# A change to a kernel

A Trainium2 kernel in Tile for eight cores. Each change is traced through the code before it is run; then its result is given, and at the end why.

## The inputs

From the reference program:

~~~python
D_MODEL = 1024
BATCH = 1
SEQ = 512
DEPTH = 1
HEAD_DIM = 64
N_MIX_HEADS = D_MODEL // HEAD_DIM
HEADS_PER_MIXER = N_MIX_HEADS // 4
GROUP_WIDTH = HEADS_PER_MIXER * HEAD_DIM
Q_BLOCK = 128
MOBA_BLOCK = 256
MOBA_TOPK = 3
MLA_Q_RANK = D_MODEL // 4
MLA_KV_RANK = D_MODEL // 8
MLA_NOPE = HEAD_DIM
MLA_ROPE = HEAD_DIM // 2
MLA_V = HEAD_DIM
ROPE_THETA = 10000.0
DILATED_BRANCHES = ((128, 1), (512, 4), (2048, 16))
SWA_WINDOW = 128
SWA_KV_HEADS = 2
SWA_KV_WIDTH = SWA_KV_HEADS * HEAD_DIM
D_FF = 4 * D_MODEL
EPS = 1e-6
NEG = -1e30
COL_WIDTHS = (GROUP_WIDTH, GROUP_WIDTH, GROUP_WIDTH,
              MLA_Q_RANK, MLA_KV_RANK, MLA_ROPE,
              GROUP_WIDTH, GROUP_WIDTH, GROUP_WIDTH,
              GROUP_WIDTH, SWA_KV_WIDTH, SWA_KV_WIDTH)
IN_COLS = sum(COL_WIDTHS)
kernel_name = "hybrid_parallel_moba_mla_dilated_swa"
_drawn_inputs = setup_float32
def setup_float32(seed: int = 0) -> dict:
    key = jax.random.key(0)
    ks = jax.random.split(key, 24)
    f = jnp.float32
    H = HEADS_PER_MIXER
    w = lambda k, shape, fan_in: jax.random.normal(k, shape, f) * (fan_in ** -0.5)
    g = lambda k, shape: 1.0 + 0.02 * jax.random.normal(k, shape, f)
    return {
        "x": jax.random.normal(ks[0], (BATCH, SEQ, D_MODEL), f),
        "attn_norm_g": g(ks[1], (DEPTH, D_MODEL)),
        "w_in": w(ks[2], (DEPTH, D_MODEL, IN_COLS), D_MODEL),
        "moba_q_g": g(ks[3], (DEPTH, HEAD_DIM)),
        "moba_k_g": g(ks[4], (DEPTH, HEAD_DIM)),
        "mla_qlat_g": g(ks[5], (DEPTH, MLA_Q_RANK)),
        "mla_kvlat_g": g(ks[6], (DEPTH, MLA_KV_RANK)),
        "mla_w_uq": w(ks[7], (DEPTH, MLA_Q_RANK, H * (MLA_NOPE + MLA_ROPE)), MLA_Q_RANK),
        "mla_w_ukv": w(ks[8], (DEPTH, MLA_KV_RANK, H * (MLA_NOPE + MLA_V)), MLA_KV_RANK),
        "mla_q_g": g(ks[9], (DEPTH, MLA_NOPE + MLA_ROPE)),
        "mla_k_g": g(ks[10], (DEPTH, MLA_NOPE + MLA_ROPE)),
        "dil_q_g": g(ks[11], (DEPTH, HEAD_DIM)),
        "dil_k_g": g(ks[12], (DEPTH, HEAD_DIM)),
        "swa_q_g": g(ks[13], (DEPTH, HEAD_DIM)),
        "swa_k_g": g(ks[14], (DEPTH, HEAD_DIM)),
        "swa_sinks": 0.5 * jax.random.normal(ks[15], (DEPTH, H), f),
        "group_out_g": g(ks[16], (DEPTH, 4, GROUP_WIDTH)),
        "w_o": w(ks[17], (DEPTH, D_MODEL, D_MODEL), D_MODEL),
        "mlp_norm_g": g(ks[18], (DEPTH, D_MODEL)),
        "w_up": w(ks[19], (DEPTH, D_MODEL, D_FF), D_MODEL),
        "w_down": w(ks[20], (DEPTH, D_FF, D_MODEL), D_FF),
    }
def setup_float32(seed=0):
    import zlib
    import numpy as np
    out = dict(_drawn_inputs(seed))
    spreads = {}
    factors = {'moba_q_g': 8.0,
     'moba_k_g': 8.0,
     'mla_qlat_g': 7.415,
     'mla_kvlat_g': 4.609,
     'mla_q_g': 6.94,
     'mla_k_g': 7.186,
     'dil_q_g': 8.0,
     'dil_k_g': 8.0,
     'swa_q_g': 8.0,
     'swa_k_g': 8.0,
     'swa_sinks': 8.0,
     'group_out_g': 3.773,
     'mlp_norm_g': 3.826}
    for name, (base, spread) in spreads.items():
        noise = np.random.default_rng([zlib.crc32(name.encode()), seed]).standard_normal(out[name].shape)
        drawn = base * np.exp(spread * noise) if base else spread * noise
        out[name] = __import__('jax').numpy.asarray(drawn.astype(out[name].dtype))
    for name, factor in factors.items():
        out[name] = (out[name] * factor).astype(out[name].dtype)
    return out
def setup_inputs():
    return {k: jnp.asarray(v).astype(jnp.bfloat16) for k, v in setup_float32(0).items()}
~~~

## The kernel

This version passes the check below.

~~~python
import numpy as np
import ml_dtypes
from contextlib import ExitStack
from concourse import mybir, bass
BF = mybir.dt.bfloat16
F16 = mybir.dt.float16
F32 = mybir.dt.float32
I32 = mybir.dt.int32
ACT = mybir.ActivationFunctionType
ALU = mybir.AluOpType
AXL = mybir.AxisListType
G8 = [list(range(8))]
EPS = 1e-6
NEG = -1e30
bf16 = ml_dtypes.bfloat16
def input_shard_spec():
    ab = ("core_a", "core_b")
    al = ("core_a", "core_b", "hbm")
    return {
        "mla_w_uq": (None, None, ab),
        "mla_w_ukv": (None, None, ab),
        "swa_sinks": (None, ab),
        "w_up": (None, None, al),
        "w_down": (None, al, None),
    }
def _consts():
    idx = np.arange(1, 13, dtype=np.float32).reshape(4, 3)
    slopes = np.exp2(-8.0 * idx / 12).astype(np.float32)
    i = np.arange(128)
    pos = np.arange(512).astype(np.float32)
    q, k = i[:, None], i[None, :]
    tri = np.where(k <= q, 0.0, NEG)
    prev = np.where(k > q, 0.0, NEG)
    dil = np.zeros((128, 512))
    for d in range(4):
        rel = q - k + d * 128
        c = ((rel <= 128) * 1 + (rel % 4 == 0) * 1 + (rel % 16 == 0) * 1) * (rel >= 0)
        dil[:, (3 - d) * 128:(4 - d) * 128] = np.where(c > 0, np.log(np.maximum(c, 1)), NEG)
    inv = 1.0 / (10000.0 ** (np.arange(0, 32, 2, dtype=np.float32) / 32))
    ang = pos[None, :] * inv[:, None]
    c, s = np.cos(ang), np.sin(ang)
    cs = np.concatenate([c, c, -s, s], 0).astype(np.float32)
    al = np.zeros((4, 9, 512), np.float32)
    ks = np.zeros((4, 6, 513), np.float32)
    qs = np.ones((4, 6, 512), np.float32)
    for h in range(4):
        for m in range(3):
            v = (slopes[h, m] * pos).astype(np.float32)
            for j in range(3):
                hi = v.astype(np.float16).astype(np.float32)
                al[h, m * 3 + j] = hi
                v = v - hi
        ks[h, 0:3, 0:512] = qs[h, 3:6] = al[h, 6:9]
        ks[h, 3:6, 512] = 1
    p = np.arange(128)
    g = (p[:, None] % 32 == p[None, :] % 32) * 1.0
    sel = np.zeros((128, 4, 64))
    for t in range(4):
        sel[p, t, t * 16 + p % 16] = 1
    dup = np.zeros((128, 128))
    for r in range(64):
        dup[64 + r, r % 32] = dup[64 + r, 32 + r % 32] = 1
    am = np.concatenate([prev, tri, dup[:, 0:64]], 1)
    bm = np.concatenate([tri, dil], 1)
    gl = np.concatenate([g, sel.reshape(128, 256)], 1)
    return (np.eye(128).astype(bf16), am.astype(bf16), bm.astype(bf16), gl.astype(bf16),
            cs, al[:, 0:6].astype(np.float16), ks.astype(np.float16), qs.astype(np.float16))
def kernel(tc, ins, outs):
    nc = tc.nc
    out = outs[0][0]
    id_d, am_d, bm_d, gl_d, cs_d, al_d, ks_d, qs_d = [
        nc.inline_tensor(a, name="kc%d" % i) for i, a in enumerate(_consts())]
    x = ins["x"][0]
    w_in = ins["w_in"][0].rearrange("(k p) c -> p k c", p=128)
    with ExitStack() as st_:
        st_.enter_context(tc.manual_schedule())
        sb = st_.enter_context(tc.sbuf_pool(name="sb", bufs=1))
        wk = st_.enter_context(tc.sbuf_pool(name="wk", bufs=2))
        ps = st_.enter_context(tc.psum_pool(name="ps", bufs=1))
        dma = nc.sync.dma_start
        pdma = nc.gpsimd.dma_start
        identt = sb.tile([128, 128], BF, name="ident")
        nc.scalar.dma_start(out=identt[:], in_=id_d[:, :])
        ident = identt[:]
        xb = sb.tile([128, 4, 1024], BF, name="xb")
        grA = sb.tile([8, 128], BF, name="grA")
        nc.scalar.dma_start(out=grA[:], in_=ins["attn_norm_g"][0].rearrange("(k p) -> k p", p=128))
        grK = sb.tile([3, 128], BF, name="grK")
        grR = sb.tile([3, 128], BF, name="grR")
        grM = sb.tile([2, 128], BF, name="grM")
        sk = sb.tile([65, 1], BF, name="sk")
        grL = sb.tile([16, 128], BF, name="grL")
        pdma(out=grK[0:1, :], in_=ins["mla_kvlat_g"][:, :])
        pdma(out=grK[1:3, :], in_=ins["mla_qlat_g"][0].rearrange("(k p) -> k p", p=128))
        for m, nm in enumerate(("moba", "dil", "swa")):
            pdma(out=grR[m:m + 1, 0:64], in_=ins[nm + "_q_g"][:, :])
            pdma(out=grR[m:m + 1, 64:128], in_=ins[nm + "_k_g"][:, :])
        pdma(out=grM[0:1, 0:96], in_=ins["mla_q_g"][:, :])
        pdma(out=grM[1:2, 0:96], in_=ins["mla_k_g"][:, :])
        wl = sb.tile([128, 8, 448], BF, name="wl")
        dma(out=wl[:, 0:4, 0:416], in_=w_in[:, 0:4, 768:1184])
        ones = sb.tile([128, 128], BF, name="ones")
        nc.vector.memset(ones[:], 1.0)
        ones = ones[:]
        pid = nc.partition_id()
        h = pid // 2
        b = pid % 2
        xo = sb.tile([64, 1024], BF, name="xo")
        dma(out=xo[:], in_=x.rearrange("(t r a) c -> r t a c", t=4, r=8)[bass.ds(pid, 1)][0])
        dma(out=wl[:, 4:8, 0:416], in_=w_in[:, 4:8, 768:1184])
        for i in range(4):
            dma(out=xb[:, i, :], in_=x[i * 128:(i + 1) * 128, :])
        nc.scalar.preload_act_table_set("natural_log_exp_and_others")
        epsc = sb.tile([128, 1], F32, name="epsc")
        nc.vector.memset(epsc[:], EPS)
        bd64 = sb.tile([128, 128], BF, name="bd64")
        nc.vector.memset(bd64[:], 0.0)
        nc.vector.memset(bd64[0:64, 0:64], 1 / 64)
        nc.vector.memset(bd64[64:128, 64:128], 1 / 64)
        ones96 = sb.tile([128, 128], BF, name="ones96")
        nc.vector.memset(ones96[:], 0.0)
        nc.vector.memset(ones96[0:96], 1.0)
        o96s = sb.tile([96, 128], BF, name="o96s")
        nc.vector.memset(o96s[:], 1 / 96)
        latSi = sb.tile([128, 4, 32], I32, name="latS")
        latS = latSi[:].bitcast(F16)
        nc.vector.memset(latSi[0:64, 3, :], 0)
        kT = [sb.tile([70, 513], F16, name="kT%d" % m) for m in range(2)]
        qT = [sb.tile([70, 512], F16, name="qT%d" % m) for m in range(2)]
        for m in range(2):
            nc.vector.memset(qT[m][64:67], 1.0)
        nc.vector.memset(kT[0][0:64, 512:513], 0.0)
        def gains(dst, n, *rows):
            pg_ = ps.tile([128, 16], BF, name="pgf", tag="st", bufs=1)
            o = 0
            for r, k in rows:
                nc.tensor.transpose(pg_[:, o:o + k], r, ident[0:k, 0:k])
                o += k
            nc.vector.tensor_copy(dst, pg_[:, 0:n])
        def dummies(n):
            pw = ps.tile([128, 512], F32, name="pw", tag="mm", bufs=3)
            for _ in range(n):
                nc.tensor.matmul(pw[:, 0:128], ones, ones, start=True, stop=True)
        gal = sb.tile([128, 11], F32, name="gal")
        ga, glt = gal[:, 0:8], gal[:, 8:11]
        xg = sb.tile([128, 8, 4, 128], F16, name="xg")
        rx = sb.tile([128, 4], F32, name="rx")
        def row_d3():
            d3s.clear()
            d3 = sb.tile([3, 512], BF, name="d3")
            nc.gpsimd.tensor_copy(d3[:].rearrange("p (t r a) -> p t r a", t=4, r=8), latAi[:].bitcast(BF)[0:3, :, 3, :].rearrange("p r (t a) -> p t r a", t=4))
            d3s.append(d3)
            return d3
        def row_rx(d3):
            prx = ps.tile([128, 4], F32, name="prx", tag="o", bufs=2)
            for i in range(4):
                nc.tensor.matmul(prx[:, i:i + 1], d3[:, i * 128:(i + 1) * 128], ones[0:3, 0:1], start=True, stop=True)
            lnx = sb.tile([128, 4], F32, name="lnx")
            nc.scalar.activation(lnx[:], prx[:], ACT.Ln)
            nc.scalar.activation(rx[:], lnx[:], ACT.Exp, scale=-0.5)
        e3 = sb.tile([3, 128], BF, name="e3")
        nc.vector.memset(e3[:], EPS)
        def x_T(i, tag="tp", bufs=2):
            tp = ps.tile([128, 8, 128], BF, name="tp", tag=tag, bufs=bufs)
            for k in range(8):
                nc.tensor.transpose(tp[:, k, :], xb[:, i, k * 128:(k + 1) * 128], ident)
            return tp
        def x_ev(i, tp, lo=0, hi=8):
            nc.vector.tensor_tensor(xg[:, lo:hi, i, :], tp[:, lo:hi, :], ga[:, lo:hi].unsqueeze(2).to_broadcast([128, hi - lo, 128]), ALU.mult)
        def x_ev_act(i, tp):
            for k in range(8):
                nc.scalar.activation(xg[:, k, i, :], tp[:, k, :], ACT.Copy, scale=ga[:, k:k + 1])
        xk = lambda k: xg[:, k].rearrange("p b c -> p (b c)")
        soi = sb.tile([128, 4, 66], I32, name="soi")
        so = soi[:].bitcast(BF)
        soq = soi[:].bitcast(F32)[:, :, 64:66]
        wo = sb.tile([128, 2, 4, 1024], BF, name="wo")
        wu = sb.tile([128, 8, 512], BF, name="wu")
        wd = sb.tile([128, 4, 1024], BF, name="wd")
        gls = sb.tile([128, 384], BF, name="gls")
        def late_loads():
            dma(out=gls[:], in_=gl_d[:, :])
            wod = ins["w_o"][0].rearrange("(m2 bb h d) c -> m2 bb d h c", m2=2, bb=2, h=4)
            for bb in range(2):
                for m2 in range(2):
                    dma(out=wo[m2 * 64:(m2 + 1) * 64, bb], in_=wod[m2, bb])
            dma(out=wu[:], in_=ins["w_up"][0].rearrange("(k p) c -> p k c", p=128))
            dma(out=wd[:], in_=ins["w_down"][0].rearrange("(k p) c -> p k c", p=128))
        def rsq(dst, src, bias=None):
            ln = wk.tile([128, 512], F32, name="ln")
            if bias is None:
                nc.scalar.activation(ln[:], src, ACT.Ln)
            else:
                nc.scalar.activation(ln[:], src, ACT.Ln, bias=bias)
            nc.scalar.activation(dst, ln[:], ACT.Exp, scale=-0.5)
        def qk_block(pqk, w, i):
            for k in range(8):
                nc.tensor.matmul(pqk[:, i * 128:(i + 1) * 128], w[:, k, :], xg[:, k, i, :], start=(k == 0), stop=(k == 7))
        def qk_pass(w, gq, gk, qT, kT, pqk=None):
            if pqk is None:
                pqk = ps.tile([128, 512], F32, name="pqk", tag="mm", bufs=3)
                for k in range(8):
                    nc.tensor.matmul(pqk[:], w[:, k, :], xk(k), start=(k == 0), stop=(k == 7))
                yield
            sqm = wk.tile([128, 512], BF, name="sq", tag="sq", bufs=3)
            nc.scalar.activation(sqm[:], pqk[:], ACT.Square)
            yield
            st = ps.tile([128, 512], F32, name="st", tag="st", bufs=1)
            nc.tensor.matmul(st[:], e3[:], d3s[0][:], start=True, stop=False)
            nc.tensor.matmul(st[:], bd64[:], sqm[:], start=False, stop=True)
            ri = wk.tile([128, 512], F32, name="rinv", tag="rinv")
            rsq(ri[:], st[:])
            yield
            nc.vector.scalar_tensor_tensor(kT[0:64, 0:512], pqk[64:128], gk, ri[64:128], ALU.mult, ALU.mult)
            nc.vector.scalar_tensor_tensor(qT[0:64], pqk[0:64], gq, ri[0:64], ALU.mult, ALU.mult)
            yield
        d3s = []
        def v_block(pv, wv, i):
            for k in range(8):
                nc.tensor.matmul(pv[:, i, :], xg[:, k, i, :], wv(k), start=(k == 0), stop=(k == 7))
        def v_rows(vt, wv):
            pv = ps.tile([128, 4, 64], F32, name="pv", tag="o", bufs=2)
            for i in range(4):
                v_block(pv, wv, i)
            v_ev(vt, pv)
        def v_ev(vt, pv):
            nc.vector.tensor_tensor(vt, pv[:], rx[:].unsqueeze(2).to_broadcast([128, 4, 64]), ALU.mult)
        def unit(m, t, qT, kT, vt, lo, mask, sink=False, rq=None):
            n = (t + 1 - lo) * 128
            e = n + sink
            S = ps.tile([128, 512], F32, name="S", tag="mm", bufs=3)
            qs = qT[:, t * 128:(t + 1) * 128]
            d = max(n - mask.shape[-1], 0)
            if d:
                nc.tensor.matmul(S[:, 0:d], qs, kT[:, lo * 128:lo * 128 + d], start=True, stop=True)
            nc.tensor.matmul(S[:, d:n], qs, kT[:, lo * 128 + d:(t + 1) * 128], start=True, stop=False)
            nc.tensor.matmul(S[:, d:n], ident, mask[:, mask.shape[-1] - (n - d):], start=False, stop=True)
            if sink:
                nc.tensor.matmul(S[:, n:e], qs, kT[:, 512:513], start=True, stop=True)
            yield
            nm = wk.tile([128, 1], F32, name="nm", bufs=4)
            nc.vector.tensor_reduce(nm[:], S[:, 0:e], AXL.X, ALU.max, negate=True)
            if rq is not None:
                nc.vector.tensor_tensor(nm[:], nm[:], rq[:, t:t + 1], ALU.mult)
            P = wk.tile([128, 512], BF, name="P", bufs=3)
            l = wk.tile([128, 1], F32, name="l", bufs=4)
            if rq is not None:
                nc.scalar.activation(P[:, 0:e], S[:, 0:e], ACT.Exp, bias=nm[:], scale=rq[:, t:t + 1], accum_out=l[:])
            else:
                nc.scalar.activation(P[:, 0:e], S[:, 0:e], ACT.Exp, bias=nm[:], accum_out=l[:])
            yield
            pt = ps.tile([128, 4, 128], BF, name="pt", tag="tp", bufs=2)
            nb = n // 128
            for j in range(nb):
                nc.tensor.transpose(pt[:, j, :], P[:, j * 128:(j + 1) * 128], ident)
            PT = wk.tile([128, 4, 128], BF, name="PT", bufs=3)
            nc.vector.tensor_copy(PT[:, 0:nb, :], pt[:, 0:nb, :])
            rl = wk.tile([128, 1], F32, name="rl", bufs=4)
            nc.vector.reciprocal(rl[:], l[:])
            yield
            po = ps.tile([128, 64], F32, name="po", tag="o", bufs=2)
            for j in range(nb):
                nc.tensor.matmul(po[:], PT[:, j, :], vt(lo + j), start=(j == 0), stop=(j == nb - 1))
            ov = so[:, t, m * 64:(m + 1) * 64]
            nc.scalar.activation(ov, po[:], ACT.Copy, scale=rl[:])
            yield
            j2 = wk.tile([128, 64], BF, name="j2")
            nc.vector.scalar_tensor_tensor(j2[:], ov, 1.0, ov, ALU.mult, ALU.mult, accum_out=soq[:, t, m:m + 1])
            yield
        def pipeline(units):
            live = []
            units = list(units)
            while units or live:
                if units:
                    live.insert(0, units.pop(0))
                for u in list(live):
                    if next(u, "end") == "end":
                        live.remove(u)
        def role_a():
            wq = sb.tile([128, 8, 128], BF, name="wqA")
            dma(out=wq[:, :, 0:64], in_=w_in[:, :, bass.ds(h * 64 + 1952, 64)])
            dma(out=wq[:, :, 64:128], in_=w_in[:, :, bass.ds((h // 2) * 64 + 2208, 64)])
            wuq = sb.tile([128, 2, 128], BF, name="wuq")
            dma(out=wuq[:, :, 0:96], in_=ins["mla_w_uq"][0].rearrange("(k p) c -> p k c", p=128))
            wukv = sb.tile([128, 128], BF, name="wukv")
            dma(out=wukv[:], in_=ins["mla_w_ukv"][0])
            cs = sb.tile([128, 512], F32, name="cs")
            dma(out=cs[64:128], in_=cs_d[:, :])
            am = sb.tile([128, 320], BF, name="am")
            wv = sb.tile([128, 8, 64], BF, name="wvA")
            dma(out=am[:], in_=am_d[:, :])
            dma(out=kT[0][64:70, :], in_=ks_d[bass.ds(h, 1)][0])
            dma(out=qT[0][64:70, :], in_=qs_d[bass.ds(h, 1)][0])
            dma(out=sk[64:65, :], in_=ins["swa_sinks"][0:1, :])
            nc.gpsimd.memset(wv[0:1, 0, 0:1], 0.0)
            dma(out=wv[:], in_=w_in[:, :, bass.ds((h // 2) * 64 + 2336, 64)])
            tri, prevtri, dup = am[:, 128:256], am[:, 0:256], am[:, 256:320]
            nc.gpsimd.tensor_copy(grM[:, 96:112], grM[:, 80:96])
            nc.gpsimd.tensor_copy(grM[:, 112:128], grM[:, 64:80])
            nc.gpsimd.tensor_copy(wuq[:, :, 96:112], wuq[:, :, 80:96])
            nc.gpsimd.tensor_copy(wuq[:, :, 112:128], wuq[:, :, 64:80])
            gr = sb.tile([128, 5], F32, name="gr")
            gains(gr[:], 5, (grM[:], 2), (grR[:], 3))
            gs = sb.tile([128, 2], F32, name="gsA")
            nc.gpsimd.tensor_scalar(gs[0:64, 1:2], gr[0:64, 4:5], 0.125, None, ALU.mult)
            nc.gpsimd.tensor_scalar(gs[:, 0:1], gr[:, 0:1], float(96 ** -0.5), None, ALU.mult)
            gk1 = sb.tile([128, 1], F32, name="gk1")
            nc.gpsimd.memset(gk1[64:128], 1.0)
            nc.gpsimd.tensor_copy(gk1[0:64], gr[0:64, 1:2])
            csg = sb.tile([128, 512], F32, name="csg")
            nc.gpsimd.tensor_copy(kT[0][64:65, 512:513], sk[64:65, :])
            pqk = ps.tile([128, 512], F32, name="pqk", tag="mm", bufs=3)
            nc.vector.tensor_scalar(csg[64:128], cs[64:128], gr[64:128, 1:2], None, ALU.mult)
            for i in range(4):
                qk_block(pqk, wq, i)
            lat = lambda c, lo=0, hi=128: latA[lo:hi, :, c, :].rearrange("p r (t a) -> p t r a", t=4)
            o4 = lambda ap: ap.rearrange("p (t r a) -> p t r a", t=4, r=8)
            kvn = sb.tile([128, 512], F16, name="kvn")
            sqk = wk.tile([128, 512], BF, name="sq", tag="sq", bufs=3)
            d3 = row_d3()
            nc.gpsimd.tensor_copy(o4(kvn[:]), lat(0))
            gate()
            late_loads()
            pn = ps.tile([128, 512], F32, name="pn", tag="mm", bufs=3)
            nc.tensor.matmul(o4(pn[0:64, :]), wukv[:, 0:64], lat(0), start=True, stop=True)
            pq = ps.tile([128, 512], F32, name="pq", tag="mm", bufs=3)
            for j in range(2):
                nc.tensor.matmul(o4(pq[:]), wuq[:, j, :], lat(1 + j), start=(j == 0), stop=(j == 1))
            krc = sb.tile([128, 512], F16, name="krc")
            nc.vector.tensor_tensor(o4(krc[64:128]), lat(3, 64), o4(csg[64:128]), ALU.mult)
            nc.vector.tensor_tensor(o4(sqk[64:96]), lat(3, 64, 96), lat(3, 64, 96), ALU.mult)
            nc.tensor.matmul(pn[64:128, :], dup[64:128, :], krc[64:128], start=True, stop=True)
            nc.scalar.activation(sqk[0:64], pn[0:64], ACT.Square)
            sqq = wk.tile([128, 512], BF, name="sq", tag="sq", bufs=3)
            nc.scalar.activation(sqq[:], pq[:], ACT.Square, scale=float(96 ** -0.5))
            st = ps.tile([128, 512], F32, name="st", tag="st", bufs=1)
            nc.tensor.matmul(st[:], o96s[0:96], sqk[0:96], start=True, stop=True)
            prq = ps.tile([128, 4], F32, name="prq", tag="o", bufs=2)
            for i in range(4):
                nc.tensor.matmul(prq[:, i:i + 1], sqq[:, i * 128:(i + 1) * 128], ones96[:, 0:1], start=True, stop=True)
            rk = wk.tile([128, 512], F32, name="rinv", tag="rinv")
            rsq(rk[:], st[:], bias=epsc[:])
            qTm = sb.tile([128, 512], F16, name="qTm")
            nc.vector.scalar_tensor_tensor(qTm[64:128], pq[64:128], gs[64:128, 0:1], cs[64:128], ALU.mult, ALU.mult)
            nc.vector.tensor_scalar(qTm[0:64], pq[0:64], gs[0:64, 0:1], None, ALU.mult)
            kTm = sb.tile([128, 512], F16, name="kTm")
            nc.vector.scalar_tensor_tensor(kTm[:], pn[:], gk1[:], rk[:], ALU.mult, ALU.mult)
            lnq = sb.tile([128, 4], F32, name="lnq")
            nc.scalar.activation(lnq[:], prq[:], ACT.Ln, bias=epsc[:])
            rq = sb.tile([128, 4], F32, name="rq")
            nc.scalar.activation(rq[:], lnq[:], ACT.Exp, scale=-0.5)
            qk = qk_pass(wq, gs[0:64, 1:2], gr[64:128, 4:5], qT[0], kT[0], pqk)
            vm = sb.tile([128, 4, 64], BF, name="vm")
            vt = sb.tile([128, 4, 64], BF, name="vtA")
            def v_mla():
                pvm = ps.tile([128, 4, 64], F32, name="pvm", tag="o", bufs=2)
                for i in range(4):
                    nc.tensor.matmul(pvm[:, i, :], kvn[:, i * 128:(i + 1) * 128], wukv[:, 64:128], start=True, stop=True)
                nc.scalar.activation(vm[:].rearrange("p i d -> p (i d)"), pvm[:].rearrange("p i d -> p (i d)"), ACT.Copy)
                next(qk)
                row_rx(d3)
                yield
            def v_swa():
                v_rows(vt[:], lambda k: wv[:, k])
                yield
            us = [unit(0, t, qTm, kTm, lambda j: vm[:, j, :], 0, tri, rq=rq) for t in range(4)]
            us += [unit(1, t, qT[0], kT[0], lambda j: vt[:, j, :], max(t - 1, 0), prevtri, sink=True) for t in range(4)]
            pipeline([us[0], v_mla(), us[1], qk, us[2], v_swa(), us[3]] + us[4:])
        def role_b():
            wq = [sb.tile([128, 8, 128], BF, name="wqB%d" % m) for m in range(2)]
            wv = sb.tile([128, 8, 2, 64], BF, name="wvB")
            bm = sb.tile([128, 640], BF, name="bm")
            for m, o in enumerate((0, 1184)):
                if m:
                    nc.gpsimd.memset(bm[0:1, 0:1], 0.0)
                    nc.gpsimd.memset(wq[1][0:1, 0, 0:1], 0.0)
                    dma(out=bm[:], in_=bm_d[:, :])
                dma(out=wq[m][:, :, 0:64], in_=w_in[:, :, bass.ds(h * 64 + o, 64)])
                dma(out=wq[m][:, :, 64:128], in_=w_in[:, :, bass.ds(h * 64 + o + 256, 64)])
                dma(out=kT[m][64:67, 0:512], in_=al_d[bass.ds(h, 1)][0][m * 3:m * 3 + 3, :])
                dma(out=wv[:, :, m, :], in_=w_in[:, :, bass.ds(h * 64 + o + 512, 64)])
            gr = sb.tile([128, 3], F32, name="grB")
            gains(gr[:], 3, (grR[:], 3))
            gs = sb.tile([64, 2], F32, name="gsB")
            nc.gpsimd.tensor_scalar(gs[:], gr[0:64, 0:2], 0.125, None, ALU.mult)
            vt = sb.tile([128, 2, 4, 64], BF, name="vtB")
            pqk = ps.tile([128, 512], F32, name="pqk", tag="mm", bufs=3)
            for i in range(4):
                qk_block(pqk, wq[0], i)
            qk = [qk_pass(wq[m], gs[:, m:m + 1], gr[64:128, m:m + 1], qT[m][0:67], kT[m][0:67, 0:512], None if m else pqk) for m in range(2)]
            d3 = row_d3()
            gate()
            late_loads()
            next(qk[0])
            row_rx(d3)
            next(qk[0])
            v_rows(vt[:, 0], lambda k: wv[:, k, 0, :])
            next(qk[0])
            next(qk[1])
            def v1():
                v_rows(vt[:, 1], lambda k: wv[:, k, 1, :])
                yield
            us = [unit(m, t, qT[m][0:67], kT[m][0:67, 0:512], lambda j, m=m: vt[:, m, j, :], 0, bm[:, 0:128] if m == 0 else bm[:, 128:640])
                  for m in range(2) for t in range(4)]
            pipeline([us[0], qk[1], us[1], us[2], v1(), us[3]] + us[4:])
        def gate():
            nc.gpsimd.tensor_copy(wo[0:1, 0, 0, 0:1], latA[0:1, 0, 0, 0:1])
            pdma(out=grL[0:8, :], in_=ins["mlp_norm_g"][0].rearrange("(k p) -> k p", p=128))
            gog = ins["group_out_g"][0].rearrange("(m2 bb) (h d) -> m2 bb h d", m2=2, h=4)
            for m2 in range(2):
                for bb in range(2):
                    pdma(out=grL[8 + bb * 4:12 + bb * 4, m2 * 64:(m2 + 1) * 64], in_=gog[m2, bb])
        r1i = sb.tile([128, 4, 66], I32, name="r1i")
        r1 = r1i[:].bitcast(BF)
        latAi = sb.tile([128, 8, 4, 32], I32, name="latA")
        latA = latAi[:].bitcast(F16)
        ev = [sb.tile([128, 8, 4, 64], BF, name="ev%d" % j) for j in range(2)]
        r3 = [sb.tile([128, 1024], BF, name="r3_%d" % t) for t in range(4)]
        fa = sb.tile([128, 4, 1024], BF, name="fa")
        with tc.collective(replica_groups=G8, shared_outs=[latAi[:], r1i[:], ev[0][:], ev[1][:], fa[:]] + [r[:] for r in r3], sems=9) as cc:
            S_ = list(cc.sems)
            dummies(22)
            gains(gal[:], 11, (grA[:], 8), (grK[:], 3))
            pxo = ps.tile([128, 8, 64], BF, name="pxo", tag="tp", bufs=2)
            for k in range(8):
                nc.tensor.transpose(pxo[:, k, :], xo[:, k * 128:(k + 1) * 128], ident[0:64, 0:64])
            dummies(9)
            cpw = lambda kk: [nc.vector.tensor_copy(wl[:, kk * 4:kk * 4 + 4, o:o + 16], wl[:, kk * 4:kk * 4 + 4, i:i + 16]) for o, i in ((416, 400), (432, 384))]
            cpw(0)
            xgo = sb.tile([128, 8, 64], F16, name="xgo")
            for k in (0, 4):
                nc.vector.tensor_tensor(xgo[:, k:k + 4], pxo[:, k:k + 4], ga[:, k:k + 4].unsqueeze(2).to_broadcast([128, 4, 64]), ALU.mult)
            junk = wk.tile([128, 1024], BF, name="junk")
            sso = sb.tile([64, 1], F32, name="sso")
            nc.scalar.activation(junk[0:64], xo[:], ACT.Square, accum_out=sso[:])
            lno = sb.tile([64, 1], F32, name="lno")
            nc.scalar.activation(lno[:], sso[:], ACT.Ln, bias=epsc[0:64], scale=1.0 / 1024)
            rxo = sb.tile([64, 3], F32, name="rxo")
            nc.scalar.activation(rxo[:, 2:3], lno[:], ACT.Exp, scale=-0.5)
            ms = sb.tile([64, 2], F32, name="ms")
            m3 = sb.tile([64, 3], BF, name="m3")
            nc.vector.tensor_scalar(ms[:, 0:1], sso[:], 1.0 / 1024, EPS, ALU.mult, ALU.add)
            nc.vector.tensor_copy(m3[:, 0:1], ms[:, 0:1])
            cpw(1)
            nc.vector.tensor_tensor(ms[:, 1:2], ms[:, 0:1], m3[:, 0:1], ALU.subtract)
            nc.vector.tensor_copy(m3[:, 1:2], ms[:, 1:2])
            for j in range(2):
                nc.vector.scalar_tensor_tensor(rxo[:, j:j + 1], rxo[:, 2:3], 1.0 / (128 << j), rxo[:, 2:3], ALU.mult, ALU.mult)
            nc.vector.tensor_tensor(m3[:, 2:3], ms[:, 1:2], m3[:, 1:2], ALU.subtract)
            dl = sb.tile([64, 3, 64], F16, name="dl")
            nc.vector.tensor_scalar(dl[:, 2, :], ident[0:64, 0:64], rxo[:, 2:3], None, ALU.mult)
            plat = ps.tile([64, 448], F32, name="plat", tag="mm", bufs=3)
            for k in range(8):
                if k == 4:
                    dummies(4)
                nc.tensor.matmul(plat[:], xgo[:, k, :], wl[:, k, :], start=(k == 0), stop=(k == 7))
            tp0 = x_T(0)
            tp1 = x_T(1)
            latr = sb.tile([64, 448], F16, name="latr")
            nc.vector.tensor_copy(latr[:, 256:448], plat[:, 256:448])
            nc.vector.tensor_copy(latr[:, 0:256], plat[:, 0:256])
            ssl = sb.tile([64, 2], F32, name="ssl")
            jl = sb.tile([64, 384], BF, name="jl")
            nc.scalar.activation(jl[:, 256:384], latr[:, 256:384], ACT.Square, accum_out=ssl[:, 0:1])
            nc.vector.scalar_tensor_tensor(jl[:, 0:256], latr[:, 0:256], 1.0, latr[:, 0:256], ALU.mult, ALU.mult, accum_out=ssl[:, 1:2])
            lnl = sb.tile([64, 2], F32, name="lnl")
            for j in range(2):
                nc.scalar.activation(lnl[:, j:j + 1], ssl[:, j:j + 1], ACT.Ln, bias=epsc[0:64], scale=rxo[:, j:j + 1])
            rl_ = sb.tile([64, 2], F32, name="rl_")
            nc.scalar.activation(rl_[:], lnl[:], ACT.Exp, scale=-0.5)
            plt = ps.tile([128, 4, 64], F32, name="plt", tag="o", bufs=2)
            nc.tensor.matmul(plt[0:3, 3, :], m3[:], ident[0:64, 0:64], start=True, stop=True)
            nc.tensor.matmul(plt[64:128, 3, :], latr[:, 384:448], dl[:, 2, :], start=True, stop=True)
            dummies(8)
            x_ev(0, tp0, 0, 4)
            for j in range(2):
                nc.vector.tensor_scalar(dl[:, j, :], ident[0:64, 0:64], rl_[:, j:j + 1], rxo[:, 2:3], ALU.mult, ALU.mult)
            nc.tensor.matmul(plt[:, 0, :], latr[:, 256:384], dl[:, 0, :], start=True, stop=True)
            for j in range(2):
                nc.tensor.matmul(plt[:, 1 + j, :], latr[:, j * 128:(j + 1) * 128], dl[:, 1, :], start=True, stop=True)
            nc.scalar.activation(latSi[:].bitcast(BF)[0:3, 3, :], plt[0:3, 3, :], ACT.Copy)
            nc.scalar.activation(latS[64:128, 3, :], plt[64:128, 3, :], ACT.Copy)
            nc.vector.tensor_tensor(latS[:, 0:3, :], plt[:, 0:3, :], glt.unsqueeze(2).to_broadcast([128, 3, 64]), ALU.mult)
            tp2 = x_T(2, "mm", 3)
            inc = cc.remote_dma_broadcast_einops(latAi[:].rearrange("p r k c -> p r (k c)"), latSi[:].rearrange("p k c -> p (k c)"), remote_sem=S_[8], repeat="R p f -> S p R f")
            cc.wait_inc(S_[8], inc, acquire=[latAi[:]])
            x_ev(0, tp0, 4, 8)
            x_ev_act(2, tp2)
            tp3 = x_T(3)
            x_ev(1, tp1)
            x_ev(3, tp3)
            with tc.If(b == 0) as cmp:
                role_a()
            with cmp.Else():
                role_b()
            identf = sb.tile([128, 128], F32, name="identf")
            nc.gpsimd.tensor_copy(identf[:], ident)
            gsumf = sb.tile([128, 128], F32, name="gsumf")
            nc.gpsimd.tensor_copy(gsumf[:], gls[:, 0:128])
            gl = sb.tile([128, 16], F32, name="gl")
            gains(gl[:], 16, (grL[:], 16))
            sel = gls[:, 128:384].rearrange("p (t c) -> p t c", t=4)
            pxo = ps.tile([128, 8, 64], BF, name="pxo", tag="tp", bufs=2)
            for k in range(8):
                nc.tensor.transpose(pxo[:, k, :], xo[:, k * 128:(k + 1) * 128], ident[0:64, 0:64])
            xoT = sb.tile([128, 8, 64], BF, name="xoT")
            nc.vector.tensor_copy(xoT[:], pxo[:])
            inc = cc.remote_dma_broadcast_einops(r1i[:], soi[:], remote_sem=S_[0], rearrange="R (S a) t f -> S (R a) t f")
            cc.wait_inc(S_[0], inc, acquire=[r1i[:]])
            sq1 = sb.tile([128, 8], F32, name="sq1")
            nc.vector.tensor_copy(sq1[:].rearrange("p (t m) -> p t m", t=4), r1i[:].bitcast(F32)[:, :, 64:66])
            pg = ps.tile([128, 8], F32, name="pg", tag="st", bufs=1)
            nc.tensor.matmul(pg[:], gsumf[:], sq1[:], start=True, stop=True)
            lg = sb.tile([128, 8], F32, name="lg")
            nc.scalar.activation(lg[:], pg[:], ACT.Ln, bias=epsc[:], scale=1.0 / 256)
            rg = sb.tile([128, 8], F32, name="rg")
            nc.scalar.activation(rg[:], lg[:], ACT.Exp, scale=-0.5)
            dg = sb.tile([128, 8, 128], BF, name="dg")
            pot = ps.tile([128, 4, 128], F32, name="pot", tag="mm", bufs=3)
            for j in range(8):
                t, m2 = j // 2, j % 2
                if j % 4 == 3:
                    nc.scalar.activation(dg[:, j, :], ident, ACT.Copy, scale=rg[:, j:j + 1])
                else:
                    (nc.gpsimd if j % 4 == 2 else nc.vector).tensor_scalar(dg[:, j, :], ident, rg[:, j:j + 1], None, ALU.mult)
                nc.tensor.matmul(pot[m2 * 64:(m2 + 1) * 64, t, :], r1[:, t, m2 * 64:(m2 + 1) * 64], dg[:, j, :], start=True, stop=True)
            oT = sb.tile([128, 2, 4, 64], BF, name="oT")
            for bb in range(2):
                nc.vector.tensor_tensor(
                    oT[:, bb].rearrange("p h (t a) -> p t h a", t=4),
                    pot[:].rearrange("p t (h b a) -> p b t h a", h=4, b=2)[:, 1 - bb],
                    gl[:, 8 + bb * 4:12 + bb * 4].unsqueeze(1).unsqueeze(3).to_broadcast([128, 4, 4, 16]), ALU.mult)
            py = ps.tile([128, 8, 64], F32, name="py", tag="mm", bufs=3)
            xmT = sb.tile([128, 8, 64], F32, name="xmT")
            xs = [sb.tile([128, 4, 64], BF, name="xs%d" % j) for j in range(2)]
            for j in range(2):
                for f in range(j * 4, j * 4 + 4):
                    for bb in range(2):
                        for hh in range(4):
                            nc.tensor.matmul(py[:, f, :], wo[:, bb, hh, f * 128:(f + 1) * 128], oT[:, bb, hh], start=(bb + hh == 0), stop=(bb + hh == 4))
                fs = slice(j * 4, j * 4 + 4)
                nc.vector.tensor_tensor(xmT[:, fs, :], py[:, fs, :], xoT[:, fs, :], ALU.add)
                nc.vector.tensor_tensor(xs[j][:], xmT[:, fs, :], gl[:, j * 4:j * 4 + 4].unsqueeze(2).to_broadcast([128, 4, 64]), ALU.mult)
                inc = cc.remote_dma_broadcast_einops(ev[j][:].rearrange("p r k c -> p r (k c)"), xs[j][:].rearrange("p k c -> p (k c)"), remote_sem=S_[1 + j], repeat="R p f -> S p R f")
                cc.wait_inc(S_[1 + j], inc, acquire=[ev[j][:]])
            uT = sb.tile([128, 4, 512], BF, name="uT")
            tags = (("mm", 3), ("mm", 3), ("o", 2), ("o", 2))
            pus = [ps.tile([128, 512], F32, name="pu%d" % f, tag=tags[f][0], bufs=tags[f][1]) for f in range(4)]
            for kk in range(2):
                for f in range(4):
                    for k in range(kk * 4, kk * 4 + 4):
                        nc.tensor.matmul(pus[f][:].rearrange("p (r c) -> p r c", r=8), wu[:, k, f * 128:(f + 1) * 128], ev[k // 4][:, :, k % 4, :], start=(k == 0), stop=(k == 7))
            for f in range(4):
                ur = wk.tile([128, 512], BF, name="ur")
                nc.scalar.activation(ur[:].rearrange("p (t r a) -> p t r a", t=4, r=8), pus[f][:].rearrange("p (r t a) -> p t r a", r=8, t=4), ACT.Relu)
                nc.vector.tensor_tensor(uT[:, f, :], ur[:], ur[:], ALU.mult)
            sqx = sb.tile([128, 8, 64], BF, name="sqx")
            nc.scalar.activation(sqx[:].rearrange("p k c -> p (k c)"), xmT[:].rearrange("p k c -> p (k c)"), ACT.Square)
            pss = ps.tile([64, 1], F32, name="pss", tag="st", bufs=1)
            for k in range(8):
                nc.tensor.matmul(pss[:], sqx[:, k, :], ones[:, 0:1], start=(k == 0), stop=(k == 7))
            r2 = sb.tile([64, 1], F32, name="r2")
            nc.vector.tensor_scalar(r2[:], pss[:], 1.0 / 1024, EPS, ALU.mult, ALU.add)
            nc.vector.reciprocal(r2[:], r2[:])
            xm = sb.tile([64, 2, 512], F32, name="xm")
            for j in range(2):
                pxm = ps.tile([64, 4, 128], F32, name="pxm", tag="tp", bufs=2)
                for k in range(4):
                    nc.tensor.transpose(pxm[:, k, :], xmT[:, j * 4 + k, :], identf[:])
                nc.scalar.activation(xm[:, j, :], pxm[:].rearrange("p k c -> p (k c)"), ACT.Copy)
            pf = [ps.tile([64, 512], F32, name="pf%d" % j, tag="o", bufs=2) for j in range(2)]
            for t in range(4):
                part = wk.tile([128, 1024], BF, name="part", bufs=4)
                for hf in range(2):
                    pd = ps.tile([128, 512], F32, name="pd", tag="mm", bufs=3)
                    for f in range(4):
                        nc.tensor.matmul(pd[:], uT[:, f, t * 128:(t + 1) * 128], wd[:, f, hf * 512:(hf + 1) * 512], start=(f == 0), stop=(f == 3))
                    if hf == 0:
                        nc.vector.tensor_copy(part[:, 0:512], pd[:])
                    else:
                        nc.scalar.activation(part[:, 512:1024], pd[:], ACT.Copy)
                inc = cc.remote_dma_broadcast_einops(r3[t][:], part[:], remote_sem=S_[3 + t], rearrange="R (S a) c -> S (R a) c")
                cc.wait_inc(S_[3 + t], inc, acquire=[r3[t][:]])
            for t in range(4):
                for hf in range(2):
                    nc.tensor.matmul(pf[hf][:], sel[:, t, :], r3[t][:, hf * 512:(hf + 1) * 512], start=(t == 0), stop=(t == 3))
            fo = sb.tile([64, 1024], BF, name="fo")
            for hf in range(2):
                nc.vector.scalar_tensor_tensor(fo[:, hf * 512:(hf + 1) * 512], pf[hf][:], r2[:], xm[:, hf, :], ALU.mult, ALU.add)
            inc = cc.remote_dma_broadcast_einops(fa[:], fo[:], remote_sem=S_[7], repeat="R (t a) c -> S (R a) t c", sizes={"t": 4})
            cc.wait_inc(S_[7], inc, acquire=[fa[:]])
            for t in range(4):
                dma(out=out[t * 128:(t + 1) * 128, :], in_=fa[:, t, :])
~~~

## The check

Each version is built for the chip and then run in the instruction-level simulator with its race detector on. The run must end, and the outputs must be finite and agree with the reference within bounds. A version can fail by a data race, a semaphore race, a deadlock, NaN or inf, wrong values, a read of memory that it has not written, or a refusal by the build. The simulator fills memory that was never written with NaN and refuses most reads of bytes that still belong to an earlier tile. Tile gives a tile its slot at its first write; tiles of one tag take their slots in the order in which the code first writes them, while other ready work may be reordered; a deadlock over slots is found when the kernel is built.

## Change 1, to the kernel above

~~~diff
--- before.py
+++ after.py
@@ -90,13 +90,13 @@
         grM = sb.tile([2, 128], BF, name="grM")
         sk = sb.tile([65, 1], BF, name="sk")
         grL = sb.tile([16, 128], BF, name="grL")
+        pdma(out=grM[0:1, 0:96], in_=ins["mla_q_g"][:, :])
+        pdma(out=grM[1:2, 0:96], in_=ins["mla_k_g"][:, :])
         pdma(out=grK[0:1, :], in_=ins["mla_kvlat_g"][:, :])
         pdma(out=grK[1:3, :], in_=ins["mla_qlat_g"][0].rearrange("(k p) -> k p", p=128))
         for m, nm in enumerate(("moba", "dil", "swa")):
             pdma(out=grR[m:m + 1, 0:64], in_=ins[nm + "_q_g"][:, :])
             pdma(out=grR[m:m + 1, 64:128], in_=ins[nm + "_k_g"][:, :])
-        pdma(out=grM[0:1, 0:96], in_=ins["mla_q_g"][:, :])
-        pdma(out=grM[1:2, 0:96], in_=ins["mla_k_g"][:, :])
         wl = sb.tile([128, 8, 448], BF, name="wl")
         dma(out=wl[:, 0:4, 0:416], in_=w_in[:, 0:4, 768:1184])
         ones = sb.tile([128, 128], BF, name="ones")
@@ -199,9 +199,10 @@
         def qk_pass(w, gq, gk, qT, kT, pqk=None):
             if pqk is None:
                 pqk = ps.tile([128, 512], F32, name="pqk", tag="mm", bufs=3)
-                for k in range(8):
-                    nc.tensor.matmul(pqk[:], w[:, k, :], xk(k), start=(k == 0), stop=(k == 7))
-                yield
+                for i in range(4):
+                    qk_block(pqk, w, i)
+                    if i % 2:
+                        yield
             sqm = wk.tile([128, 512], BF, name="sq", tag="sq", bufs=3)
             nc.scalar.activation(sqm[:], pqk[:], ACT.Square)
             yield
@@ -212,6 +213,7 @@
             rsq(ri[:], st[:])
             yield
             nc.vector.scalar_tensor_tensor(kT[0:64, 0:512], pqk[64:128], gk, ri[64:128], ALU.mult, ALU.mult)
+            yield
             nc.vector.scalar_tensor_tensor(qT[0:64], pqk[0:64], gq, ri[0:64], ALU.mult, ALU.mult)
             yield
         d3s = []
@@ -295,23 +297,13 @@
             nc.gpsimd.memset(wv[0:1, 0, 0:1], 0.0)
             dma(out=wv[:], in_=w_in[:, :, bass.ds((h // 2) * 64 + 2336, 64)])
             tri, prevtri, dup = am[:, 128:256], am[:, 0:256], am[:, 256:320]
-            nc.gpsimd.tensor_copy(grM[:, 96:112], grM[:, 80:96])
-            nc.gpsimd.tensor_copy(grM[:, 112:128], grM[:, 64:80])
             nc.gpsimd.tensor_copy(wuq[:, :, 96:112], wuq[:, :, 80:96])
             nc.gpsimd.tensor_copy(wuq[:, :, 112:128], wuq[:, :, 64:80])
-            gr = sb.tile([128, 5], F32, name="gr")
-            gains(gr[:], 5, (grM[:], 2), (grR[:], 3))
-            gs = sb.tile([128, 2], F32, name="gsA")
-            nc.gpsimd.tensor_scalar(gs[0:64, 1:2], gr[0:64, 4:5], 0.125, None, ALU.mult)
-            nc.gpsimd.tensor_scalar(gs[:, 0:1], gr[:, 0:1], float(96 ** -0.5), None, ALU.mult)
-            gk1 = sb.tile([128, 1], F32, name="gk1")
-            nc.gpsimd.memset(gk1[64:128], 1.0)
-            nc.gpsimd.tensor_copy(gk1[0:64], gr[0:64, 1:2])
+            nc.gpsimd.tensor_copy(kT[0][64:65, 512:513], sk[64:65, :])
             csg = sb.tile([128, 512], F32, name="csg")
-            nc.gpsimd.tensor_copy(kT[0][64:65, 512:513], sk[64:65, :])
             pqk = ps.tile([128, 512], F32, name="pqk", tag="mm", bufs=3)
             nc.vector.tensor_scalar(csg[64:128], cs[64:128], gr[64:128, 1:2], None, ALU.mult)
-            for i in range(4):
+            for i in range(3):
                 qk_block(pqk, wq, i)
             lat = lambda c, lo=0, hi=128: latA[lo:hi, :, c, :].rearrange("p r (t a) -> p t r a", t=4)
             o4 = lambda ap: ap.rearrange("p (t r a) -> p t r a", t=4, r=8)
@@ -330,42 +322,40 @@
             nc.vector.tensor_tensor(o4(krc[64:128]), lat(3, 64), o4(csg[64:128]), ALU.mult)
             nc.vector.tensor_tensor(o4(sqk[64:96]), lat(3, 64, 96), lat(3, 64, 96), ALU.mult)
             nc.tensor.matmul(pn[64:128, :], dup[64:128, :], krc[64:128], start=True, stop=True)
-            nc.scalar.activation(sqk[0:64], pn[0:64], ACT.Square)
+            qk_block(pqk, wq, 3)
+            qk = qk_pass(wq, gs[0:64, 3:4], gr[64:128, 4:5], qT[0], kT[0], pqk)
             sqq = wk.tile([128, 512], BF, name="sq", tag="sq", bufs=3)
             nc.scalar.activation(sqq[:], pq[:], ACT.Square, scale=float(96 ** -0.5))
-            st = ps.tile([128, 512], F32, name="st", tag="st", bufs=1)
-            nc.tensor.matmul(st[:], o96s[0:96], sqk[0:96], start=True, stop=True)
+            nc.scalar.activation(sqk[0:64], pn[0:64], ACT.Square)
+            next(qk)
             prq = ps.tile([128, 4], F32, name="prq", tag="o", bufs=2)
             for i in range(4):
                 nc.tensor.matmul(prq[:, i:i + 1], sqq[:, i * 128:(i + 1) * 128], ones96[:, 0:1], start=True, stop=True)
+            st = ps.tile([128, 512], F32, name="st", tag="tp", bufs=2)
+            nc.tensor.matmul(st[:], o96s[0:96], sqk[0:96], start=True, stop=True)
             rk = wk.tile([128, 512], F32, name="rinv", tag="rinv")
             rsq(rk[:], st[:], bias=epsc[:])
-            qTm = sb.tile([128, 512], F16, name="qTm")
-            nc.vector.scalar_tensor_tensor(qTm[64:128], pq[64:128], gs[64:128, 0:1], cs[64:128], ALU.mult, ALU.mult)
-            nc.vector.tensor_scalar(qTm[0:64], pq[0:64], gs[0:64, 0:1], None, ALU.mult)
-            kTm = sb.tile([128, 512], F16, name="kTm")
-            nc.vector.scalar_tensor_tensor(kTm[:], pn[:], gk1[:], rk[:], ALU.mult, ALU.mult)
             lnq = sb.tile([128, 4], F32, name="lnq")
             nc.scalar.activation(lnq[:], prq[:], ACT.Ln, bias=epsc[:])
             rq = sb.tile([128, 4], F32, name="rq")
             nc.scalar.activation(rq[:], lnq[:], ACT.Exp, scale=-0.5)
-            qk = qk_pass(wq, gs[0:64, 1:2], gr[64:128, 4:5], qT[0], kT[0], pqk)
+            row_rx(d3)
+            next(qk)
+            vt = sb.tile([128, 4, 64], BF, name="vtA")
+            qTm = sb.tile([128, 512], F16, name="qTm")
+            nc.vector.scalar_tensor_tensor(qTm[64:128], pq[64:128], gs[64:128, 0:1], cs[64:128], ALU.mult, ALU.mult)
+            nc.vector.tensor_scalar(qTm[0:64], pq[0:64], gs[0:64, 0:1], None, ALU.mult)
             vm = sb.tile([128, 4, 64], BF, name="vm")
-            vt = sb.tile([128, 4, 64], BF, name="vtA")
-            def v_mla():
-                pvm = ps.tile([128, 4, 64], F32, name="pvm", tag="o", bufs=2)
-                for i in range(4):
-                    nc.tensor.matmul(pvm[:, i, :], kvn[:, i * 128:(i + 1) * 128], wukv[:, 64:128], start=True, stop=True)
-                nc.scalar.activation(vm[:].rearrange("p i d -> p (i d)"), pvm[:].rearrange("p i d -> p (i d)"), ACT.Copy)
-                next(qk)
-                row_rx(d3)
-                yield
-            def v_swa():
-                v_rows(vt[:], lambda k: wv[:, k])
-                yield
+            pvm = ps.tile([128, 4, 64], F32, name="pvm", tag="o", bufs=2)
+            for i in range(4):
+                nc.tensor.matmul(pvm[:, i, :], kvn[:, i * 128:(i + 1) * 128], wukv[:, 64:128], start=True, stop=True)
+            nc.vector.tensor_copy(vm[:], pvm[:])
+            kTm = sb.tile([128, 512], F16, name="kTm")
+            nc.vector.scalar_tensor_tensor(kTm[:], pn[:], gk1[:], rk[:], ALU.mult, ALU.mult)
+            v_rows(vt[:], lambda k: wv[:, k])
             us = [unit(0, t, qTm, kTm, lambda j: vm[:, j, :], 0, tri, rq=rq) for t in range(4)]
             us += [unit(1, t, qT[0], kT[0], lambda j: vt[:, j, :], max(t - 1, 0), prevtri, sink=True) for t in range(4)]
-            pipeline([us[0], v_mla(), us[1], qk, us[2], v_swa(), us[3]] + us[4:])
+            pipeline([us[0], us[1], qk] + us[2:])
         def role_b():
             wq = [sb.tile([128, 8, 128], BF, name="wqB%d" % m) for m in range(2)]
             wv = sb.tile([128, 8, 2, 64], BF, name="wvB")
@@ -379,15 +369,11 @@
                 dma(out=wq[m][:, :, 64:128], in_=w_in[:, :, bass.ds(h * 64 + o + 256, 64)])
                 dma(out=kT[m][64:67, 0:512], in_=al_d[bass.ds(h, 1)][0][m * 3:m * 3 + 3, :])
                 dma(out=wv[:, :, m, :], in_=w_in[:, :, bass.ds(h * 64 + o + 512, 64)])
-            gr = sb.tile([128, 3], F32, name="grB")
-            gains(gr[:], 3, (grR[:], 3))
-            gs = sb.tile([64, 2], F32, name="gsB")
-            nc.gpsimd.tensor_scalar(gs[:], gr[0:64, 0:2], 0.125, None, ALU.mult)
             vt = sb.tile([128, 2, 4, 64], BF, name="vtB")
             pqk = ps.tile([128, 512], F32, name="pqk", tag="mm", bufs=3)
             for i in range(4):
                 qk_block(pqk, wq[0], i)
-            qk = [qk_pass(wq[m], gs[:, m:m + 1], gr[64:128, m:m + 1], qT[m][0:67], kT[m][0:67, 0:512], None if m else pqk) for m in range(2)]
+            qk = [qk_pass(wq[m], gs[0:64, 1 + m:2 + m], gr[64:128, 2 + m:3 + m], qT[m][0:67], kT[m][0:67, 0:512], None if m else pqk) for m in range(2)]
             d3 = row_d3()
             gate()
             late_loads()
@@ -396,13 +382,13 @@
             next(qk[0])
             v_rows(vt[:, 0], lambda k: wv[:, k, 0, :])
             next(qk[0])
-            next(qk[1])
+            next(qk[0])
             def v1():
                 v_rows(vt[:, 1], lambda k: wv[:, k, 1, :])
                 yield
             us = [unit(m, t, qT[m][0:67], kT[m][0:67, 0:512], lambda j, m=m: vt[:, m, j, :], 0, bm[:, 0:128] if m == 0 else bm[:, 128:640])
                   for m in range(2) for t in range(4)]
-            pipeline([us[0], qk[1], us[1], us[2], v1(), us[3]] + us[4:])
+            pipeline([qk[1], us[0], us[1], us[2], v1(), us[3]] + us[4:])
         def gate():
             nc.gpsimd.tensor_copy(wo[0:1, 0, 0, 0:1], latA[0:1, 0, 0, 0:1])
             pdma(out=grL[0:8, :], in_=ins["mlp_norm_g"][0].rearrange("(k p) -> k p", p=128))
@@ -471,8 +457,18 @@
             plt = ps.tile([128, 4, 64], F32, name="plt", tag="o", bufs=2)
             nc.tensor.matmul(plt[0:3, 3, :], m3[:], ident[0:64, 0:64], start=True, stop=True)
             nc.tensor.matmul(plt[64:128, 3, :], latr[:, 384:448], dl[:, 2, :], start=True, stop=True)
+            nc.gpsimd.tensor_copy(grM[:, 96:112], grM[:, 80:96])
+            nc.gpsimd.tensor_copy(grM[:, 112:128], grM[:, 64:80])
+            gr = sb.tile([128, 5], F32, name="gr")
             dummies(8)
             x_ev(0, tp0, 0, 4)
+            gains(gr[:], 5, (grM[:], 2), (grR[:], 3))
+            gs = sb.tile([128, 4], F32, name="gs")
+            nc.gpsimd.tensor_scalar(gs[:, 0:1], gr[:, 0:1], float(96 ** -0.5), None, ALU.mult)
+            nc.gpsimd.tensor_scalar(gs[0:64, 1:4], gr[0:64, 2:5], 0.125, None, ALU.mult)
+            gk1 = sb.tile([128, 1], F32, name="gk1")
+            nc.gpsimd.memset(gk1[64:128], 1.0)
+            nc.gpsimd.tensor_copy(gk1[0:64], gr[0:64, 1:2])
             for j in range(2):
                 nc.vector.tensor_scalar(dl[:, j, :], ident[0:64, 0:64], rl_[:, j:j + 1], rxo[:, 2:3], ALU.mult, ALU.mult)
             nc.tensor.matmul(plt[:, 0, :], latr[:, 256:384], dl[:, 0, :], start=True, stop=True)
@@ -486,6 +482,7 @@
             cc.wait_inc(S_[8], inc, acquire=[latAi[:]])
             x_ev(0, tp0, 4, 8)
             x_ev_act(2, tp2)
+            dummies(8)
             tp3 = x_T(3)
             x_ev(1, tp1)
             x_ev(3, tp3)
~~~

### Trace

**Step 1. Hunks.**
- Loads: `grM` is loaded before `grK` and `grR` on the gpsimd queue.
- `qk_pass`: the `pqk is None` path uses `qk_block` with yields after blocks 1 and 3; a yield separates the `kT` and `qT` writes.
- `role_a` head: the `grM` copies, `gr`, `gs` and `gk1` go, the `sk` copy moves up, and three `qk_block` calls run instead of four.
- `role_a` body: block 3 and `qk` come earlier, `st` moves to tag "tp", `row_rx`, `pvm` and `v_rows` are inline, and there is a new pipeline list.
- `role_b`: own `gr`/`gs` go, there are new column indices, `next(qk[0])` replaces `next(qk[1])`, and the pipeline starts with `qk[1]`.
- Collective body: `gr`, `gs` [128,4] and `gk1` are made there by a `gains` call (tag "st"); `dummies(8)` is added before `x_T(3)`.

**Step 2. Names and first writers.** Does any role still assign `gr`, `gs` or `gk1`, making it local and unbound? Both assignments are removed, so the names resolve to the enclosing `kernel` scope, where they are bound before `role_a()` or `role_b()` is called. `grM[:, 96:128]` is written by the two moved gpsimd copies from columns 64:96, which the two loads fill. The copies stand above `gains(gr[:], 5, (grM[:], 2), (grR[:], 3))`, so all 128 columns exist at the transpose, in both roles.

**Step 3. Columns.** The transposes give `gr` columns 0 = mla_q, 1 = mla_k, 2 = moba, 3 = dil, 4 = swa, with q on partitions 0:64 and k on 64:128 for the last three. `gs[0:64, 1:4]` takes `gr[0:64, 2:5]` times 0.125, so its columns 1, 2, 3 are moba, dil, swa. `role_a` passes `gs[0:64, 3:4]` and `gr[64:128, 4:5]`: swa. `role_b` passes `1 + m` and `2 + m`: m=0 moba, m=1 dil. The unwritten `gs[64:128, 1:4]` is never read. The PSUM page warns that a 2-byte transpose with an odd count zeroes the next half-word: the three-wide write at columns 2..4 spoils column 5, and the copy takes only 0:5. It starts at byte 4, so its pairs are aligned.

**Step 4. Engines in the moved gains.** The gpsimd operations touch only SBUF: `grM`, `gr`, `gs`, `gk1`. VectorE evacuates `pgf`. The "st" slot was last held by the `pgf` of `gal`, read long before. Could VectorE wait in a ring? `tensor_copy(dst, pg_...)` waits on PE, which waits on the gpsimd copies, which wait only on early loads. The following `dl` operations are not needed by those transposes, so no ring forms.

**Step 5. Added dummies.** `dummies(8)` takes an "mm" slot after `tp2`. The three slots then have `tp2` live until `x_ev_act(2, tp2)`, while `plat` and the earlier `pw` tiles are finished. `pw` has no reader. In the roles, `pqk`, `pn` and `pq` need three slots; `tp2` is freed by ScalarE copies that precede them and depend only on `ga` and `tp2`. `tp3` needs `tp0`, freed by `x_ev(0, tp0, 4, 8)`, written above.

**Step 6. Block 3 after other matmuls.** Does the split of `pqk` harm accumulation? Blocks 0..2 complete their eight-matmul groups before `pn` and `pq` start, and those lie in other banks. Block 3's `start` clears bits over the bank, but not data, as the Trainium skill's PSUM page says, and no group in that bank is open. The first reader, `Square` on `pqk[:]`, is emitted by `next(qk)` after block 3. In `role_b` the yield after block 1 also falls between closed groups, with other banks used meanwhile.

**Step 7. role_a buffers.** The "sq" tag has three slots: `sqk`, `sqq`, `sqm`, with no fourth. "rinv" has two: `rk` and `ri`. "ln" has two. `st` on "tp" is 512 fp32 = 2 KiB, the size of a `tp` tile; both earlier holders, `tp1` and `tp3`, are freed by `x_ev`, and ScalarE's `Ln` frees `st`. The second `st`, inside `qk`, takes tag "st". "o" runs `prq`, `prx`, `pvm`, `pv`: `pvm` needs `prq`, freed by `lnq`, written earlier; `pv` needs `prx` (freed by `lnx`) or `pvm` (freed by the `vm` copy). Each release precedes its taker in the code.

**Step 8. role_a generator.** With `pqk` given, `next(qk)` once does Square; a second does `st` and `ri`, reading `d3s[0]`, set by `row_d3`. The rest is kT, then qT. Pipeline `[us0, us1, qk, us2, ...]`:
- trip 1: us0 S.
- trip 2: us1 S; us0 exp.
- trip 3: qk kT; us1 exp; us0 transposes.
- trip 4: us2 S; qk qT; us1 transposes; us0 po.
- trip 5: us3 S; qk ends.
- trip 6: us4 S, the first reader of `qT[0]`, `kT[0]`.

Both writes precede trip 6. `vt` is filled by `v_rows` before the pipeline, after `row_rx` wrote `rx`; `vm` is also written before it.

**Step 9. "mm" in that pipeline.** Could S0 or S2 wait on `pqk`, whose last read is only in trip 4? At S0, `pq` is freed by the two `qTm` writes and `pn` by `kTm`, all written before. S0 and S1 take those two. S2 in trip 4 stands before the qT read, so it needs S0's slot: S0's last reader is the exp of trip 2. A free slot therefore exists. S3 follows S1's exp of trip 3. A strict rotation would hand S0 the slot of `pqk`, but the language text describes a free pool and slots at first write, which leaves no cycle.

**Step 10. role_b generator.** `qk[0]` gets four `next` calls: Square, st/ri, kT, qT. All its writes precede the pipeline; the added yield is matched by the extra call. For `[qk1, us0, us1, us2, v1, us3, us4...]`:
- trip 1: blocks 0,1.
- trip 2: us0 S; blocks 2,3.
- trip 3: us1 S; us0 exp; Square.
- trip 4: us2 S; us1 exp; st/ri.
- trip 5: v1; us2 exp; kT.
- trip 6: us3 S; qT.
- trip 7: us4 S, the first with m=1.

The qT write at the end of trip 6 precedes it. "mm": the new `pqk`, S0 and S1 fill three slots; S2 in trip 4 takes S0's, freed in trip 3; S3 takes a later freed one, and the `pqk` read ends in trip 6. In "o", v1's `pv` and us0's `po` share two slots, both earlier tiles being read by then. `vt[:, 1]` is written in trip 5 and first read by us4's fourth stage in trip 10.

**Step 11. Operand rules.** `scalar_tensor_tensor` in `qk_pass` has one PSUM tensor, `pqk`, and one SBUF tensor, `ri`. The `kTm` write likewise has `pn` with `rk`. The new `tensor_copy(vm[:], pvm[:])` has equal [128,4,64] shapes, PSUM to SBUF. No gpsimd operand is in PSUM.

**Step 12. Remaining order.** The moved `sk` copy still follows both the `ks_d` load into `kT[0][64:70]` and the `sk` load in the code, so it overwrites the sink column last. The gpsimd memset of `wv[0:1, 0, 0:1]` still precedes the `wuq` and `sk` copies, so the sync queue's `wv` load does not wait behind them. No semaphore call of the collective was altered; `latAi` is still acquired before `row_d3`.

**Step 13. Weighing.** No ring, unwritten read or wrong column was found. The riskiest new access is S2 in `role_a` taking an "mm" slot while `pqk` is still unread by qT; us0's `nc.scalar.activation(P[:, 0:e], S[:, 0:e], ACT.Exp...)` in trip 2 closes it. Next is `qT[1]` in `role_b`, closed by one trip. The forecast is a pass, with a slot deadlock as the main residual risk.

Verdict before the run: it passes the check (chance of passing: 88 in 100).

### Result

The version passed the check.

## Why change 1 passed

A near version read memory that it had not written, or went out of bounds:

~~~text
concourse.bass_interp.WorkerFailure: Worker process crashed during simulation: 2 (exit code 1), 4 (exit code 1), 6 (exit code 1), 8 (exit code 1)
Worker 2 raised RuntimeError: Attempt to read data for sbuf tensor qT1_160 (id: 25) accessed memory that's partially uninitialized
(The other workers' errors are in this exception's `raised`, and on stderr.)
~~~

From that version to this one:

~~~diff
--- before.py
+++ after.py
@@ -389,5 +389,5 @@
             us = [unit(m, t, qT[m][0:67], kT[m][0:67, 0:512], lambda j, m=m: vt[:, m, j, :], 0, bm[:, 0:128] if m == 0 else bm[:, 128:640])
                   for m in range(2) for t in range(4)]
-            pipeline([us[0], qk[1], us[1], us[2], v1(), us[3]] + us[4:])
+            pipeline([qk[1], us[0], us[1], us[2], v1(), us[3]] + us[4:])
         def gate():
             nc.gpsimd.tensor_copy(wo[0:1, 0, 0, 0:1], latA[0:1, 0, 0, 0:1])
~~~

The easiest place to break is `qT[1]` in `role_b`. The generator `qk[1]` advances one stage per trip: two block pairs, Square, `st` with `ri`, `kT`, and only sixth `qT`. `pipeline` does `live.insert(0, units.pop(0))` and steps the newest first, so a unit entering in a trip issues its S before older entries step.

`pipeline([qk[1], us[0], us[1], us[2], v1(), us[3]] + us[4:])` enters `qk[1]` in trip 1: `kT` is written in trip 5, `qT` in trip 6. `us[4]`, the first unit with m=1, enters in trip 7, after both writes.

The near version's `pipeline([us[0], qk[1], us[1], us[2], v1(), us[3]] + us[4:])` leaves `us[4]` in trip 7 but puts `qk[1]` in trip 2: `kT` falls in trip 6 and `qT` in trip 7. There `us[4]` steps first, so its S matmul is issued before the `qT[1][0:64]` write. Rows 64 to 66 were set by `nc.vector.memset(qT[m][64:67], 1.0)`, which matches "partially uninitialized" for `qT1_160`. Four workers failed, as many as take `role_b`; that pairing is likely, since the message does not name roles.

The deciding rule comes from the code: a read issued before its write has no earlier write to wait for.

On a chip. No chip run of this version is shown, and a pass in the simulator leaves that open.

The trace in hindsight. Step 10 decided it: it ran the `role_b` list by hand and put `qT` in trip 6 and the first m=1 S in trip 7, and both recount correctly. Step 1 is wrong in one clause: in `role_a` only `qk` comes earlier, while block 3 comes later, after the `pn` and `pq` matmuls, as Step 6 rightly takes it. Step 13 ranked the "mm" slot for S2 in `role_a` above this place, although the near run broke at `qT[1]`; it did name that place second, "closed by one trip". Step 9 left a doubt over strict rotation of slots and rested on the description of a free pool; the pass settles that the build found no slot cycle.

To carry over. When a generator in a newest-first software pipeline gains a yield or changes its place in the list, count the trip of its last write against the trip in which the first reader enters; in an equal trip the newer reader is issued first.
